# A change to a kernel

A Trainium2 kernel in Tile. Each change is traced through the code before it is run; then its result is given, and at the end why.

## The inputs

From the reference program:

~~~python
D_MODEL = 1024
BATCH = 1
SEQ = 1024
DEPTH = 2
GRID_W = 64
CTX_LEN = 256
N_MOD = 6
EPS = 1e-6
ROPE_THETA = 10000.0
BLOCK = 128
CONV_DIM = 512
MLA_HEADS = 8
MLA_Q_LORA = 256
MLA_KV_LORA = 128
MLA_NOPE = 64
MLA_ROPE = 32
MLA_V = 64
SWA_HEADS = 16
SWA_KV_HEADS = 4
SWA_HEAD_DIM = 64
WINDOW = 128
N_EXPERTS = 16
EC_CAPACITY = 2
D_FF_EXPERT = 1024
AB_SPLITS = [CONV_DIM, 2 * CONV_DIM, 3 * CONV_DIM, 3 * CONV_DIM + MLA_Q_LORA, 3 * CONV_DIM + MLA_Q_LORA + MLA_KV_LORA]
AB_IN = 3 * CONV_DIM + MLA_Q_LORA + MLA_KV_LORA + MLA_ROPE
AB_OUT = CONV_DIM + MLA_HEADS * MLA_V
SWA_QKV = (SWA_HEADS + 2 * SWA_KV_HEADS) * SWA_HEAD_DIM
N_EVEN = (DEPTH + 1) // 2
N_ODD = DEPTH // 2
kernel_name = "hybrid_dit_conv_mla_swa_ecmoe"
_drawn_inputs = setup_inputs
def setup_inputs(seed: int = 0) -> dict:
    key = jax.random.key(seed)
    ks = jax.random.split(key, 32)
    nrm = jax.random.normal
    D, F, E = D_MODEL, D_FF_EXPERT, N_EXPERTS
    f32 = jnp.float32
    return {
        "x": nrm(ks[0], (BATCH, SEQ, D), f32),
        "c": nrm(ks[1], (BATCH, D), f32),
        "ctx": nrm(ks[2], (BATCH, CTX_LEN, D), f32),
        "c_ctx": nrm(ks[3], (D,), f32),
        "mod_w": nrm(ks[4], (DEPTH, D, N_MOD * D), f32) * (0.5 * D ** -0.5),
        "mod_b": nrm(ks[5], (DEPTH, N_MOD * D), f32) * 0.01,
        "norm1_g": 1.0 + 0.01 * nrm(ks[6], (DEPTH, D), f32),
        "norm2_g": 1.0 + 0.01 * nrm(ks[7], (DEPTH, D), f32),
        "ab_w_in": nrm(ks[8], (N_EVEN, D, AB_IN), f32) * D ** -0.5,
        "conv_w": nrm(ks[9], (N_EVEN, 3, CONV_DIM), f32) * 3 ** -0.5,
        "conv_b": nrm(ks[10], (N_EVEN, CONV_DIM), f32) * 0.01,
        "mla_q_norm_g": 1.0 + 0.01 * nrm(ks[11], (N_EVEN, MLA_Q_LORA), f32),
        "mla_w_uq": nrm(ks[12], (N_EVEN, MLA_Q_LORA, MLA_HEADS * (MLA_NOPE + MLA_ROPE)), f32) * MLA_Q_LORA ** -0.5,
        "mla_kv_norm_g": 1.0 + 0.01 * nrm(ks[13], (N_EVEN, MLA_KV_LORA), f32),
        "mla_w_ukv": nrm(ks[14], (N_EVEN, MLA_KV_LORA, MLA_HEADS * (MLA_NOPE + MLA_V)), f32) * MLA_KV_LORA ** -0.5,
        "ab_w_out": nrm(ks[15], (N_EVEN, AB_OUT, D), f32) * AB_OUT ** -0.5,
        "swa_w_qkv": nrm(ks[16], (N_ODD, D, SWA_QKV), f32) * D ** -0.5,
        "swa_sink": nrm(ks[17], (N_ODD, SWA_HEADS), f32) * 0.5,
        "swa_w_out": nrm(ks[18], (N_ODD, SWA_HEADS * SWA_HEAD_DIM, D), f32) * (SWA_HEADS * SWA_HEAD_DIM) ** -0.5,
        "router_w": nrm(ks[19], (DEPTH, D, E), f32) * D ** -0.5,
        "exp_w_gate": nrm(ks[20], (DEPTH, E, D, F), f32) * D ** -0.5,
        "exp_w_up": nrm(ks[21], (DEPTH, E, D, F), f32) * D ** -0.5,
        "exp_w_down": nrm(ks[22], (DEPTH, E, F, D), f32) * F ** -0.5,
        "final_g": 1.0 + 0.01 * nrm(ks[23], (D,), f32),
    }
def setup_inputs(seed=0):
    import zlib
    import numpy as np
    out = dict(_drawn_inputs(seed))
    spreads = {}
    factors = {'ctx': 8.452,
     'mod_b': 4.027,
     'norm1_g': 22.716,
     'norm2_g': 64.0,
     'conv_b': 200.0,
     'mla_q_norm_g': 200.0,
     'mla_w_uq': 10.469,
     'mla_kv_norm_g': 200.0,
     'swa_sink': 8.0,
     'final_g': 200.0,
     'c_ctx': 3.152,
     'mla_w_ukv': 3.641,
     'swa_w_qkv': 2.741,
     'swa_w_out': 2.749}
    for name, (base, spread) in spreads.items():
        noise = np.random.default_rng([zlib.crc32(name.encode()), seed]).standard_normal(out[name].shape)
        drawn = base * np.exp(spread * noise) if base else spread * noise
        out[name] = __import__('jax').numpy.asarray(drawn.astype(out[name].dtype))
    for name, factor in factors.items():
        out[name] = (out[name] * factor).astype(out[name].dtype)
    return out
~~~

## The kernel

This version passes the check below. Parts that the changes do not touch are left out, as marked.

~~~python
import numpy as np
from contextlib import ExitStack, contextmanager
import concourse.bass as bass
from concourse import mybir
from concourse._compat import with_exitstack
from concourse.masks import make_identity
F32 = mybir.dt.float32
QUEUES = {mybir.EngineType.PE, mybir.EngineType.Activation, mybir.EngineType.DVE, mybir.EngineType.Pool, mybir.EngineType.SP}
F32R = mybir.dt.float32r
BF16 = mybir.dt.bfloat16
I32 = mybir.dt.int32
U32 = mybir.dt.uint32
# ... lines 13 to 17 left out
D = 1024
NX = 1024
NC = 256
NT = NX + NC
TC = NC // 128
TX = NX // 128
TT = NT // 128
E = 16
# ... lines 26 to 56 left out
def hybrid_block_kernel(ctx, tc, A, out, dbg=None, upto=99):
# ... lines 58 to 75 left out
        bufs, banks = cur["tags"][tag]
# ... lines 77 to 104 left out
    def rstd(pool_, ss, n, dim, tag):
# ... lines 106 to 108 left out
        dve.tensor_scalar(v, ss, 1.0 / dim, EPS, op0=ALU.mult, op1=ALU.add)
        dve.tensor_scalar(y.bitcast(I32), v.bitcast(I32), -0.5, 1597463007.0, op0=ALU.mult, op1=ALU.add)
        for _ in range(3):
            dve.tensor_tensor(t, y, y, op=ALU.mult)
            dve.tensor_tensor(t, t, v, op=ALU.mult)
            dve.tensor_scalar(t, t, -0.5, 1.5, op0=ALU.mult, op1=ALU.add)
            dve.tensor_tensor(y, y, t, op=ALU.mult)
        return y
    def load_bcast(dst, src, offset, n):
        sp.dma_start(dst, _ap(src, offset, [[0, 128], [1, n]]))
# ... lines 119 to 124 left out
    def scale_rows(pool_, l, s, i, g):
        t = mod_bcast(pool_, l, s, i, f"A{i}_{s}")
        dve.scalar_tensor_tensor(t, t, 1.0, g, op0=ALU.add, op1=ALU.mult)
# ... lines 128 to 169 left out
    def layer0_mixer():
        rs = ExitStack()
        with sbuf("l0h") as hp, psum("l0p", A=(4, 1), B=(2, 1), C=(2, 1)):
            hT = [[hp.tile([128, 8, 256], F32R, name=f"hT{g}_{i}") for i in range(2)] for g in range(5)]
            with sbuf("l0x") as xp:
                ssx = xp.tile([128, TT], F32, name="ssx")
# ... lines 176 to 178 left out
                for t in range(TT):
                    xt = xp.tile([128, D], F32, tag="xt", bufs=TT, name="xt")
                    sp.dma_start(xt, A["xin"][t * 128:(t + 1) * 128, :])
                    xts.append(xt)
                ng = xp.tile([128, D], F32, name="ng")
                load_bcast(ng, A["norm1_g"], 0, D)
                A1, B1 = {}, {}
                for s in (1, 0):
                    A1[s] = scale_rows(xp, 0, s, 1, ng)
                    B1[s] = mod_bcast(xp, 0, s, 0, f"B1_{s}")
                rx = {}
                for t in range(TT):
                    s = 1 if t < TC else 0
                    h = xp.tile([128, D], F32, tag="h", bufs=2, name="h")
                    act.activation(h, xts[t], AF.Square, accum_out=ssx[:, t:t + 1])
                    if t % 2:
                        rx[t - 1] = rstd(xp, ssx[:, t - 1:t + 1], 2, D, "rx")
                for t in range(TT):
# ... lines 197 to 209 left out
            with sbuf("l0w") as wp:
# ... lines 211 to 218 left out
                        raw = wp.tile([128, 4, n], F32, tag="raw", bufs=2, name="raw")
# ... lines 220 to 226 left out
                for j in range(4):
# ... lines 228 to 240 left out
                    for g in range(5):
                        sl = slice(g * 256, (g + 1) * 256)
# ... lines 243 to 245 left out
                    for zo, yo, n in zc:
                        yy = y[:, yo:yo + n]
                        dve.tensor_scalar(yy, z[:, zo - 1:zo - 1 + n], cw[:, j, 0:1], None, op0=ALU.mult)
                        dve.scalar_tensor_tensor(yy, z[:, zo:zo + n], cw[:, j, 1:2], yy, op0=ALU.mult, op1=ALU.add)
                        dve.scalar_tensor_tensor(yy, z[:, zo + 1:zo + 1 + n], cw[:, j, 2:3], yy, op0=ALU.mult, op1=ALU.add)
                    for g in range(5):
                        sl = slice(g * 256, (g + 1) * 256)
                        dve.scalar_tensor_tensor(y[:, sl], y[:, sl], cw[:, j, 3:4], proj(0, g), op0=ALU.add, op1=ALU.mult)
# ... lines 254 to 271 left out
                load_bcast(glat[:, :256], A["mla_q_norm_g"], 0, 256)
                load_bcast(glat[:, 256:], A["mla_kv_norm_g"], 0, 128)
# ... lines 274 to 277 left out
                for t in range(TT):
# ... lines 279 to 286 left out
                    ss = wp.tile([128, 2], F32, tag="ssl", bufs=2, name="ssl")
                    act.activation(junk, p[:, :256], AF.Square, accum_out=ss[:, 0:1])
                    act.activation(junk[:, :128], p[:, 256:384], AF.Square, accum_out=ss[:, 1:2],
                                   scale=float(np.sqrt(2.0)))
                    r = rstd(wp, ss, 2, 256, "rl")
# ... lines 292 to 310 left out
                    ts = slice(t * 128, (t + 1) * 128)
# ... lines 312 to 317 left out
        with sbuf("l0a") as ap_:
            qtok = [ap_.tile([128, 8, 96], F32, name=f"qtok{t}") for t in range(TT)]
            V = [ap_.tile([128, 8, 2, 64], F32R, name=f"V{t}") for t in range(TT)]
            wk = [ap_.tile([128, 512], F32R, name=f"wk{i}") for i in range(2)]
            with sbuf("l0q") as qp, psum("l0v", A=(4, 1)):
# ... lines 323 to 336 left out
                for t in range(TT):
                    ts = slice(t * 128, (t + 1) * 128)
# ... lines 339 to 344 left out
                    for c in range(2):
# ... lines 346 to 349 left out
                        act.activation(qt[:, c * 4:(c + 1) * 4, :], p.rearrange("p (h d) -> p h d", d=96), AF.Copy, scale=sc)
# ... lines 351 to 362 left out
                if "q0" in dbg:
                    for t in range(TT):
# ... lines 365 to 369 left out
            with sbuf("l0b") as bp, psum("l0s", S=(2, 2), M=(1, 1), T=(2, 1), O=(1, 1)):
                qT = {}
                class Pair:
# ... lines 373 to 406 left out
                    def eM(self, u):
                        nm = self.bias(u)
                        act.activation(self.P[u][:, self.nk - 256:self.nk], self.Mb[:, u * 256:u * 256 + 256], AF.Exp,
                                       bias=nm, accum_out=self.sm[u][:, 0:1])
                    def e(self, u):
                        if self.g:
                            nm = self.bias(u)
                            act.activation(self.P[u][:, :1024], self.Sb[u], AF.Exp, bias=nm, accum_out=self.sm[u][:, 1:2])
# ... lines 415 to 419 left out
                    def T(self, u, c):
# ... lines 421 to 429 left out
                        us = slice(u * 128, (u + 1) * 128)
# ... lines 431 to 460 left out
                class Head:
                    def K(self, h, j):
# ... lines 463 to 474 left out
                        if j in (1, 3, 4):
                            t0 = {1: 0, 3: 4, 4: 8}[j]
                            n = min(4, TT - t0)
# ... lines 478 to 480 left out
                            ts = slice(t0 * 128, (t0 + n) * 128)
# ... lines 482 to 493 left out
                with tc.manual_schedule():
# ... lines 495 to 515 left out
    class Weights:
# ... lines 517 to 532 left out
        def tile(self, shape):
            p, bufs = self.raws[self.turn]
            self.turn = (self.turn + 1) % len(self.raws)
            return p.tile(shape, F32, tag="raw", bufs=bufs, name="raw")
        def load(self, n=1):
            for src in self.todo[:n]:
                raw = self.tile([128, src.shape[0] // 128, src.shape[1]])
                sp.dma_start(raw, src.rearrange("(k p) f -> p k f", p=128))
                self.raw.append(raw)
            del self.todo[:n]
        def parts(self, raw, eng=None):
            wh, wl = [self.split.tile(list(raw.shape), F32R, tag=t, bufs=4, name=t) for t in ("wh", "wl")]
            act.copy(wh, raw)
            (eng or dve).tensor_sub(wl, raw, wh.bitcast(F32))
            return raw, wh, wl
        def convert(self, n, eng=None):
            for _ in range(n):
                self.ready.append(self.parts(self.raw.pop(0), eng))
        def get(self):
            if not self.ready:
                if not self.raw:
                    self.load()
                self.convert(1)
            return self.ready.pop(0)
    class OutWeights:
        def __init__(self, name, w_dram, bufs):
            self.st = ExitStack()
            self.pool = self.st.enter_context(sbuf(name))
            self.w_dram, self.bufs, self.raw = w_dram, bufs, []
            self.close = self.st.close
        def load(self, n):
            for c in range(len(self.raw), n):
                raw = self.pool.tile([128, 2, D], F32, tag="raw", bufs=self.bufs, name="raw")
                sp.dma_start(raw, self.w_dram[c * 256:(c + 1) * 256, :].rearrange("(k p) f -> p k f", p=128))
                self.raw.append(raw)
        def get(self, c):
            self.load(c + 1)
            return self.raw[c]
    class Out:
        def __init__(self, l, w_out, res_x, res_c, h2x_, acc_x_, W, wp):
            self.l, self.w_out, self.W, self.wp = l, w_out, W, wp
            self.src = lambda t: res_c(t) if t < TC else res_x(t - TC)
            self.acc = lambda t: (acc_c.rearrange("(t j) n -> t (j n)", j=4)[t * 128:(t + 1) * 128, :] if t < TC
                                  else acc_x_[(t - TC) * 128:(t - TC + 1) * 128, :])
            self.h2 = lambda t: (h2c[t * 128:(t + 1) * 128, :] if t < TC else h2x_[(t - TC) * 128:(t - TC + 1) * 128, :])
            self.wh, self.wl, self.mods, self.lg = [], [], {}, {}
            self.rr = {s: wp.tile([128, TX], F32, name=f"rr{s}") for s in range(2)}
        def weights(self, c):
            _, h_, l_ = self.W.parts(self.w_out.get(c))
            self.wh.append(h_)
            self.wl.append(l_)
        def gate(self, s):
# ... lines 585 to 599 stand in the diff
            self.i = t if t < TC else t - TC
        def load_y(self):
            self.yT = self.wp.tile([128, 8, 128], F32, tag="yT", bufs=2, name="yT")
            sp.dma_start(self.yT, yTd[:, :, self.t * 128:self.t * 128 + 128].rearrange("k p t -> p k t"))
        def load_x(self):
            self.xt = self.wp.tile([128, D], F32, tag="xt", bufs=2, name="xt")
            sp.dma_start(self.xt, self.o.src(self.t))
        def hi(self):
            self.yh, self.yl = [self.wp.tile([128, 8, 128], F32R, tag=n, bufs=2, name=n) for n in ("yh", "yl")]
            act.copy(self.yh, self.yT)
        def lo(self):
            dve.tensor_sub(self.yl, self.yT, self.yh.bitcast(F32))
        def M(self, n, ks):
            o, ns = self.o, slice(n * 512, (n + 1) * 512)
            if 0 in ks:
                self.pp[n] = bank("A", "pw")
            for k in ks:
                for a, b in ((self.yh, o.wl), (self.yh, o.wh), (self.yl, o.wh)):
                    pe.matmul(self.pp[n], a[:, k], b[k // 2][:, k % 2, ns], start=(k == 0 and b is o.wl),
                              stop=(k == 7 and a is self.yl))
                    yield
        def xn(self, n):
            if n == 0:
                self.x = self.wp.tile([128, D], F32, tag="xn", bufs=2, name="xn")
                self.ss = self.wp.tile([128, 2], F32, tag="ss", bufs=2, name="ss")
            ns = slice(n * 512, (n + 1) * 512)
            dve.tensor_tensor(self.x[:, ns], self.pp[n], self.o.mods[self.s][0][:, ns], op=ALU.mult)
            dve.tensor_add(self.x[:, ns], self.x[:, ns], self.xt[:, ns])
        def keep(self):
            sp.dma_start(self.o.acc(self.t), self.x)
        def sq(self, n):
            if n == 0:
                self.h = self.wp.tile([128, D], F32, tag="h2", bufs=2, name="h2")
            ns = slice(n * 512, (n + 1) * 512)
            act.activation(self.h[:, ns], self.x[:, ns], AF.Square, accum_out=self.ss[:, n:n + 1])
        def norm(self):
            r = self.o.rr[self.s][:, self.i:self.i + 1]
            v, y, t = [self.wp.tile([128, 1], F32, tag=n, bufs=2, name=n) for n in ("nv", "ny", "nt")]
            dve.tensor_scalar(v, self.ss[:, 0:1], self.ss[:, 1:2], D * EPS, op0=ALU.add, op1=ALU.add)
            dve.tensor_scalar(y.bitcast(I32), v.bitcast(I32), -0.5, 1597463007.0, op0=ALU.mult, op1=ALU.add)
            c = 1.0
            for _ in range(3):
                dve.scalar_tensor_tensor(t, y, v, y, op0=ALU.mult, op1=ALU.mult)
                dve.scalar_tensor_tensor(y, t, -3.0 / (c * c), y, op0=ALU.add, op1=ALU.mult)
                c = -0.5 * c ** 3
            dve.tensor_scalar(r, y, c * float(D) ** 0.5, None, op0=ALU.mult)
        def mul(self):
            dve.scalar_tensor_tensor(self.h, self.x, self.o.rr[self.s][:, self.i:self.i + 1], self.o.mods[self.s][1],
                                     op0=ALU.mult, op1=ALU.mult)
        def add(self):
            dve.tensor_add(self.h, self.h, self.o.mods[self.s][2])
        def store(self):
            sp.dma_start(self.o.h2(self.t), self.h)
        def T(self, b):
            self.pt[b] = bank("B", "pxT")
            for j in range(4):
                pe.transpose(self.pt[b][:, j * 128:(j + 1) * 128], self.x[:, (b * 4 + j) * 128:(b * 4 + j + 1) * 128], ident)
        def copy(self, b):
            if b == 0:
                self.xT = self.wp.tile([128, 8, 128], F32, tag="xT", bufs=1, name="xT")
            act.copy(self.xT[:, b * 4:b * 4 + 4, :], self.pt[b].rearrange("p (k t) -> p k t", t=128))
        def R(self):
            lg = self.o.lg
            if self.s not in lg:
                lg[self.s] = bank("C", "lg")
            c0 = self.i * E
            for k in range(8):
                pe.matmul(lg[self.s][:, c0:c0 + E], self.xT[:, k], router[self.o.l, self.s][0][:, k], start=k == 0, stop=k == 7)
    def mixer_out(l, w_out, res_x, res_c, h2x_, acc_x_, routed, W):
        with sbuf("ow") as wp, psum("owp", A=(4, 1), B=(2, 1), C=(2, 1)), tc.manual_schedule(engines=QUEUES):
            o = Out(l, w_out, res_x, res_c, h2x_, acc_x_, W, wp)
            tiles = [OutTile(o, t) for t in list(range(TC, TT)) + ([0, 1] if l == 0 else [])]
            def run(g):
                for _ in g:
                    pass
            def take(g, n):
                for _ in range(n):
                    next(g, None)
            tiles[0].load_y()
# ... lines 679 to 685 stand in the diff
            tiles[0].hi()
            tiles[0].lo()
            for c in range(1, 4):
                o.weights(c)
            def steps(j):
                x, y, z = tiles[j], tiles[j - 1] if j else None, tiles[j + 1] if j + 1 < len(tiles) else None
                if j + 2 < len(tiles):
                    tiles[j + 2].load_y()
                if y:
                    y.xn(1)
                    y.keep()
                    y.sq(1)
                if z:
                    z.load_x()
                    if z.s not in o.mods:
                        o.gate(z.s)
                m0, m1 = x.M(0, range(8)), x.M(1, range(8))
                if j == 0:
                    for k in range(0, 8, 2):
                        yield from x.M(0, range(k, k + 2))
                        yield from x.M(1, range(k, k + 2))
                    x.xn(0)
                    x.sq(0)
                    z.hi()
                    z.lo()
                    x.T(0)
                    x.copy(0)
                    return
                for _ in range(9):
# ... lines 715 to 721 stand in the diff
                    yield
                y.R()
# ... lines 724 to 730 stand in the diff
                for _ in range(9):
                    next(m1)
# ... lines 733 to 758 stand in the diff
                    W.load(W.first)
            if l == 0:
                rest = steps(8)
                take(rest, 15)
                def more():
                    yield from rest
                    yield from steps(9)
                    yield from last(tiles[9])
            else:
                rest = last(tiles[7])
                next(rest)
                def more():
                    yield from rest
            fill = more()
            for _ in route_x(wp, o.lg[0], o.rr[0], l, tk, routed):
# ... lines 774 to 782 stand in the diff
            pool.dma_start(dbg[f"xm{l}"][NC:], acc_x_)
    def load_routers(tag, l, ss):
        with sbuf("rtr") as p:
            rw = p.tile([128, 8, E], F32, name="rw")
            sp.dma_start(rw, A["router_w"][l].rearrange("(k p) e -> p k e", p=128))
            for s in ss:
                rows = p.tile([24, 128], F32, tag="rrow", bufs=2, name="rrow")
                for i, r in enumerate((mod_row(l, s, 4), A["norm2_g"][l], mod_row(l, s, 3))):
                    sp.dma_start(rows[i * 8:i * 8 + 8, :], r.rearrange("(k p) -> k p", p=128))
                pc = bank(tag, "prc")
                pe.transpose(pc[:, :24], rows, ident[:24, :24])
                c = p.tile([128, 3, 8], F32, tag="rcol", bufs=2, name="rcol")
                act.copy(c, pc[:, :24].rearrange("p (r k) -> p r k", k=8))
                dve.scalar_tensor_tensor(c[:, 0], c[:, 0], 1.0, c[:, 1], op0=ALU.add, op1=ALU.mult)
                ra = rp.tile([128, 8, E], F32, tag="rA", bufs=2, name="rA")
                dve.tensor_tensor(ra, rw, c[:, 0].unsqueeze(2).to_broadcast([128, 8, E]), op=ALU.mult)
                pb = bank(tag, "prb")
                for k in range(8):
                    pe.matmul(pb[:, :E], c[:, 2, k:k + 1].to_broadcast([128, 128]), rw[:, k], start=k == 0, stop=k == 7)
                rb = rp.tile([128, E], F32, tag="rB", bufs=2, name="rB")
                act.copy(rb, pb[:, :E])
                router[l, s] = ra, rb
    def softmax_experts(wp, lg, rr, nt, l, s):
        W = [128, nt, E]
        lv = lg[:, :nt * E].rearrange("p (t e) -> p t e", e=E)
        m = wp.tile([128, nt], F32, tag=f"rm{s}", name="rm")
        aff = wp.tile(W, F32, tag=f"raff{s}", name="raff")
        dve.tensor_tensor(aff, lv, rr[:, :nt].unsqueeze(2).to_broadcast(W), op=ALU.mult)
        yield
        dve.tensor_tensor(aff, aff, router[l, s][1].unsqueeze(1).to_broadcast(W), op=ALU.add)
        yield
        dve.reduce_max(m, aff, axis=AX.X)
        yield
        dve.tensor_tensor(aff, aff, m.unsqueeze(2).to_broadcast(W), op=ALU.subtract)
        act.activation(aff, aff, AF.Exp)
        yield
        dve.reduce_sum(m, aff, axis=AX.X)
        yield
        dve.reciprocal(m, m)
        yield
        dve.tensor_tensor(aff, aff, m.unsqueeze(2).to_broadcast(W), op=ALU.mult)
        yield
        return aff
    def route_ctx(wp, lg, rr):
        cap = 2 * NC // E
        g = softmax_experts(wp, lg, rr, TC, 0, 1)
        while True:
            try:
                next(g)
            except StopIteration as done:
                aff = done.value
                break
        work = [wp.tile([E, NC], F32, tag="cwork", bufs=2, name="work") for i in range(2)]
        p = bank("B", "paf")
        for j in range(TC):
            pe.transpose(p[:E, j * 128:(j + 1) * 128], aff[:, j, :], ident)
        act.copy(work[0], p[:E, :NC])
        val = wp.tile([E, cap], F32, name="cval")
        ids = wp.tile([E, cap], U32, name="cids")
        for r in range(cap // 8):
            rs8 = slice(r * 8, r * 8 + 8)
            w, w2 = work[r % 2], work[(r + 1) % 2]
            dve.max(val[:, rs8], w)
            if r < cap // 8 - 1:
                dve.match_replace(w2, val[:, rs8], w, -1.0)
            dve.max_index(ids[:, rs8], val[:, rs8], w)
        idf = wp.tile([E, cap], F32, name="cidf")
        dve.tensor_copy(idf, ids)
        p = bank("B", "pidx")
        gi = rp.tile([128, E], I32, tag="cgi", name="cgi")
        gv = rp.tile([128, E], F32, tag="cgv", name="cgv")
        gg = rp.tile([128, 4], I32, tag="cgg", name="cgg")
        for j in range(4):
            js = slice(32 * j, 32 * j + 32)
            pe.matmul(p[js, :E], idf, ident[:E, :E], start=True, stop=True)
            pe.matmul(p[js, E:2 * E], val, ident[:E, :E], start=True, stop=True)
        for j in range(4):
            js = slice(32 * j, 32 * j + 32)
            dve.tensor_scalar(gi[js, :], p[js, :E], 4.0, float(j), op0=ALU.mult, op1=ALU.add)
            dve.tensor_copy(gg[js, :], p[js, j:E:4])
        dve.tensor_copy(gv, p[:, E:2 * E])
        return gi, gv, gg
    def route_x(wp, lg, rr, l, tk, routed):
        aff = yield from softmax_experts(wp, lg, rr, TX, l, 0)
# ... lines 867 to 872 left out
        for r in range(16):
            rs8 = slice(r * 8, r * 8 + 8)
# ... lines 875 to 884 left out
        dve.tensor_scalar(pair[:, :, 1].bitcast(I32), ids, tk[:, 417:418], None, op0=ALU.add)
# ... lines 886 to 927 left out
        dve.tensor_scalar(cm, val, tc_, None, op0=ALU.is_gt, op1=ALU.add, accum_out=g)
        yield
        dve.tensor_scalar(cm, val, tc_, None, op0=ALU.is_equal, op1=ALU.add, accum_out=q)
# ... lines 931 to 934 left out
        dve.tensor_scalar(x1, p[:, 0:1], -1.0, 128.0, op0=ALU.mult, op1=ALU.add)
# ... lines 936 to 945 left out
        dve.scalar_tensor_tensor(ind, p[:, 144:256], -2048.0, ind, op0=ALU.add, op1=ALU.mult)
# ... lines 947 to 957 left out
        routed[0] = look_up
    def load_gates2(l, p):
        cg2 = None
        g2 = mod_bcast(p, l, 0, 5, "g2")
        if l == 0:
            cg2 = p.tile([128, 256], F32, name="cg2")
            for j in range(4):
                sp.dma_start(cg2[32 * j:32 * j + 32, :],
                             modr[0, 1, 5 * D + j * 256:5 * D + (j + 1) * 256].partition_broadcast(32))
        return g2, cg2
    class Last:
        def __init__(self, p):
            self.pool = p
            self.pick = p.tile([128, NX], F32R, name="pick")
            self.idf = p.tile([128, 1], F32, name="idf")
            self.yh, self.yl = [p.tile([128, D], F32R, name=n) for n in ("lyh", "lyl")]
        def choose(self, gi, tokens):
            load_bcast(tokens, A["tokens"], 0, NX)
            pool.tensor_copy(self.idf, gi)
            pool.tensor_scalar(self.pick, tokens, self.idf, None, op0=ALU.is_equal)
        def spread(self, t, tag):
            pp = []
            for n in range(2):
                ns = slice(n * 512, (n + 1) * 512)
                p = bank(tag, "plast")
                pe.matmul(p, self.pick[:, t * 128:(t + 1) * 128], self.yl[:, ns], start=True, stop=False)
                pe.matmul(p, self.pick[:, t * 128:(t + 1) * 128], self.yh[:, ns], start=False, stop=True)
                pp.append(p)
            return pp
    def moe(l, h2x_, acc_x_, routed, W, gates2, extra, last, then=None):
        gi, gv = {}, {}
        with sbuf("moe") as mp, psum("mop", A=(4, 1), B=(2, 1), C=(2, 1)):
            g2, cg2 = gates2
            if l == 0:
                cgi, cgv, cgg = routed[1]
            def prep(e):
                xg = mp.tile([128, D], F32, tag="xg", bufs=2, name="xg")
                gi[e], gv[e] = routed[0](e)
                pool.indirect_dma_start(out=xg, out_offset=None, in_=h2x_,
                                        in_offset=bass.IndirectOffsetOnAxis(ap=gi[e], axis=0))
                xh = mp.tile([128, 8, 128], F32R, tag="xh", bufs=2, name="xh")
                xl = mp.tile([128, 8, 128], F32R, tag="xl", bufs=2, name="xl")
                for b, p in enumerate(transposes8(xg)):
                    bs = slice(b * 4, b * 4 + 4)
                    hilo(xh[:, bs, :], xl[:, bs, :], p.rearrange("p (k t) -> p k t", t=128))
                return xh, xl
            def prep_ctx(e):
                cx = mp.tile([128, D], F32, tag="cx", name="cx")
                pool.indirect_dma_start(out=cx, out_offset=None, in_=h2c,
                                        in_offset=bass.IndirectOffsetOnAxis(ap=cgg[:, e // 4:e // 4 + 1], axis=0))
                cT = mp.tile([128, 8, 128], F32, tag="cT", bufs=1, name="cT")
                for b, p in enumerate(transposes8(cx)):
# ... lines 1010 to 1017 stand in the diff
                hh, hl = [], []
                if l == 0:
                    chT = mp.tile([128, 8, 32], F32, tag="chT", bufs=2, name="chT")
                for n in range(2):
                    pg, pu = bank("A", "pg"), bank("A", "pu")
                    pcg = bank("C", "pcg")[:, :256] if l == 0 else None
                    for c in range(2):
                        gr, gh, gl = W.get()
                        ur, uh, ul = W.get()
                        for j in range(4):
                            k = c * 4 + j
                            pe.matmul(pg, xh[:, k], gl[:, j], start=k == 0, stop=False)
                            pe.matmul(pg, xh[:, k], gh[:, j], start=False, stop=False)
                            pe.matmul(pu, xh[:, k], ul[:, j], start=k == 0, stop=False)
                            pe.matmul(pu, xh[:, k], uh[:, j], start=False, stop=False)
                            pe.matmul(pg, xl[:, k], gh[:, j], start=False, stop=k == 7)
                            pe.matmul(pu, xl[:, k], uh[:, j], start=False, stop=k == 7)
                        if l == 0:
                            for j in range(4):
                                k = c * 4 + j
                                for q in range(4):
                                    w = (gr, ur)[q // 2]
                                    pe.matmul(pcg[q * 32:q * 32 + 32, :], cT[:, k, es], w[:, j, (q % 2) * 256:(q % 2) * 256 + 256],
                                              start=k == 0, stop=k == 7)
                    sil = mp.tile([128, 512], F32, tag="sil", bufs=2, name="sil")
                    hid = mp.tile([128, 512], F32, tag="hid", bufs=2, name="hid")
                    act.activation(sil, pg, AF.Silu)
                    dve.tensor_tensor(hid, sil, pu, op=ALU.mult)
                    (p,) = transposes8(hid, 4)
                    hh.append(mp.tile([128, 4, 128], F32R, tag="hh", bufs=4, name="hh"))
                    hl.append(mp.tile([128, 4, 128], F32R, tag="hl", bufs=4, name="hl"))
                    hilo(hh[n], hl[n], p.rearrange("p (k t) -> p k t", t=128))
                    if l == 0:
                        csl = mp.tile([64, 256], F32, tag="csl", bufs=1, name="csl")
                        cuc = mp.tile([64, 256], F32, tag="cuc", bufs=1, name="cuc")
                        act.copy(cuc, pcg[64:128, :])
                        act.activation(csl, pcg[:64, :], AF.Silu)
                        dve.tensor_tensor(csl, csl, cuc, op=ALU.mult)
                        p = bank("B", "pct")
                        for j in range(2):
                            pe.transpose(p[:, j * 64:(j + 1) * 64], csl[:, j * 128:(j + 1) * 128], ident[:64, :64])
                        act.copy(chT[:, n * 4:n * 4 + 4, :].rearrange("p (c j) t -> p j c t", j=2),
                                 p[:, :128].rearrange("p (j c t) -> p j c t", j=2, c=2))
                if e == E - 1:
                    last.choose(gi[e], mp.tile([128, NX], F32, tag="xg", bufs=2, name="tokens"))
                if e + 1 < E:
                    xT = prep(e + 1)
                    if l == 0 and (e + 1) % 4 == 0:
                        cT = prep_ctx(e + 1)
                wd = [W.get() for _ in range(4)]
                if e == E - 1 and then:
                    then()
                def down():
                    pd = [bank("C", "pd") for _ in range(2)]
                    for k in range(8):
                        w = wd[k // 2]
                        for n in range(2):
                            ns = slice(n * 512, (n + 1) * 512)
                            pe.matmul(pd[n], hh[k // 4][:, k % 4], w[2][:, k % 2, ns], start=k == 0, stop=False)
                            pe.matmul(pd[n], hh[k // 4][:, k % 4], w[1][:, k % 2, ns], start=False, stop=False)
                        for n in range(2):
                            ns = slice(n * 512, (n + 1) * 512)
                            pe.matmul(pd[n], hl[k // 4][:, k % 4], w[1][:, k % 2, ns], start=False, stop=k == 7)
                    yo = mp.tile([128, D], F32, tag="yo", bufs=1, name="yo")
                    for n in range(2):
                        ns = slice(n * 512, (n + 1) * 512)
                        dve.scalar_tensor_tensor(yo[:, ns], pd[n], gv[e], g2[:, ns], op0=ALU.mult, op1=ALU.mult)
                        if e == E - 1:
                            hilo(last.yh[:, ns], last.yl[:, ns], yo[:, ns])
                    if e < E - 1:
                        pool.indirect_dma_start(out=acc_x_, out_offset=bass.IndirectOffsetOnAxis(ap=gi[e], axis=0),
                                                in_=yo, in_offset=None, compute_op=ALU.add)
                def down_ctx():
# ... lines 1091 to 1097 left out
                    pool.indirect_dma_start(out=acc_c, out_offset=bass.IndirectOffsetOnAxis(ap=cgi[:, e:e + 1], axis=0),
                                            in_=yc, in_offset=None, compute_op=ALU.add)
# ... lines 1100 to 1107 left out
            W.less(mp)
    def layer1_mixer(st1, last, load_qkv, w_qkv, cols, x_first):
        with sbuf("l1w") as wp, psum("l1p", A=(4, 1), B=(2, 1), C=(2, 1)):
# ... lines 1111 to 1120 left out
            class Tile:
                def __init__(self, t):
                    self.t, self.s, self.pp = t, 1 if t < TC else 0, {}
                    self.rows = slice((t - TC) * 128, (t - TC + 1) * 128)
# ... lines 1125 to 1142 left out
                def add(self):
                    if not self.s:
                        for n in range(2):
                            ns = slice(n * 512, (n + 1) * 512)
                            dve.tensor_add(self.xt[:, ns], self.pl[n], self.xt[:, ns])
                        sp.dma_start(x1[self.rows, :], self.xt)
                    if "xo0" in dbg:
                        pool.dma_start(dbg["xo0"][self.t * 128:(self.t + 1) * 128, :], self.xt)
                def sq(self):
                    self.xr = wp.tile([128, D], F32, tag="xr", bufs=2, name="xr")
                    self.ss = wp.tile([128, 1], F32, tag="ss", bufs=3, name="ss")
                    act.activation(self.xr, self.xt, AF.Square, accum_out=self.ss)
                def norm(self):
                    r = rstd(wp, self.ss, 1, D, "r")
                    act.activation(self.xr, self.xt, AF.Copy, scale=r[:, 0:1])
# ... lines 1158 to 1161 left out
                def parts(self):
                    for b in range(2):
                        bs = slice(b * 4, b * 4 + 4)
                        h = wp.tile([128, 4, 128], F32, tag="h", bufs=2, name="h")
                        for k in range(4):
                            act.activation(h[:, k], self.pt[b][:, k * 128:(k + 1) * 128], AF.Identity,
                                           scale=cols[:, 2 + self.s, b * 4 + k:b * 4 + k + 1],
# ... lines 1169 to 1171 left out
                def M(self, steps, *cols_):
                    if 0 in steps:
                        for c in cols_:
                            self.pp[c] = bank("A", "pqkv")
                    for k in steps:
                        for c in cols_:
                            cc = slice(c * 512, (c + 1) * 512)
                            mm3(self.pp[c], self.hh[:, k], self.hl[:, k], wh[k][:, cc], wl[k][:, cc], k == 0, k == 7)
# ... lines 1180 to 1190 left out
                def kv(self):
                    ks = wp.tile([128, 2, 4, 64], F32, tag="ks", bufs=2, name="ks")
                    act.copy(ks, self.pp[2].rearrange("p (i h d) -> p i h d", i=2, d=64))
                    rows = slice(self.t * 128, (self.t + 1) * 128)
# ... lines 1195 to 1201 left out
                def q(self, c):
# ... lines 1203 to 1206 left out
                    self.rope(self.qs[:, c * 8:(c + 1) * 8, :], self.pp[c].rearrange("p (h d) -> p h d", d=64), 8, 2)
                    if c == 1:
                        sp.dma_start(qd[self.rows, :], self.qs.rearrange("p h d -> p (h d)"))
            tiles = [Tile(t) for t in (2, 3, 4, 5, 6, 7, 8, 0, 9, 1)]
            with tc.manual_schedule(engines=QUEUES):
                x, y = tiles[:2]
                for z in tiles[:4]:
# ... lines 1214 to 1217 left out
                x.add()
# ... lines 1219 to 1222 left out
                x.norm()
# ... lines 1224 to 1231 left out
                y.add()
# ... lines 1233 to 1236 left out
                y.norm()
# ... lines 1238 to 1240 left out
                for j in range(TT):
                    x = tiles[j]
                    x1_, x2 = tiles[j + 1:j + 2], tiles[j + 2:j + 3]
# ... lines 1244 to 1249 left out
                    for y in tiles[j + 4:j + 5]:
# ... lines 1251 to 1259 left out
                    if j:
                        x.M(range(8), 2)
                        tiles[j - 1].q(1)
                    for y in x2:
                        y.add()
                        y.sq()
                        y.norm()
# ... lines 1267 to 1279 left out
        with sbuf("l1a") as ap_, sbuf("l1k", side="right") as kp, psum("l1s", S=(2, 2), B=(2, 1), O=(1, 1), R=(1, 1)):
            kT = [ap_.tile([128, 4, NT], F32R, name=f"k1T{i}") for i in range(2)]
            V = []
            for t in range(TT):
# ... lines 1284 to 1292 left out
                ts = slice(t * 128, (t + 1) * 128)
# ... lines 1294 to 1304 left out
            load_bcast(sinkb, A["swa_sink"], 0, 16)
# ... lines 1306 to 1315 left out
            class Unit:
# ... lines 1317 to 1351 left out
                def e(self, h):
                    P = self.P[h] = ap_.tile([128, 640], F32, tag="P", bufs=5, name="P1")
                    act.activation(P[:, :self.nk], self.Sb[h][:, NC:NC + self.nk], AF.Exp, bias=self.nm[:, h:h + 1],
                                   accum_out=self.sm[:, h:h + 1])
# ... lines 1356 to 1419 left out
            with tc.manual_schedule():
# ... lines 1421 to 1440 left out
    with ExitStack() as st:
        raws = st1.enter_context(sbuf("raw0", side="right"))
        split = st.enter_context(sbuf("split0", side="right"))
        W = Weights(0, [(raws, 5)] * 5, split)
        W.first = 5
        gates2 = load_gates2(0, split)
        routed = {}
        mixer_out(0, pre, lambda t: A["xin"][NC + t * 128:NC + (t + 1) * 128, :],
                  lambda t: A["xin"][t * 128:(t + 1) * 128, :], h2x, acc_x, routed, W)
# ... lines 1450 to 1455 left out
        for s in range(2):
            dve.scalar_tensor_tensor(cols[:, 2 + s], cols[:, 2 + s], 1.0, cols[:, 4], op0=ALU.add, op1=ALU.mult)
# ... lines 1458 to 1460 left out
            raw = raws.tile([128, 1536], F32, tag="raw", bufs=5, name="raw1")
# ... lines 1462 to 1466 left out
            raw = raws.tile([128, 2, D], F32, tag="raw", bufs=5, name="x_first")
# ... lines 1468 to 1471 left out
        moe(0, h2x, acc_x, routed, W, gates2, 2, last, ahead)
# ... lines 1473 to 1477 left out
    with ExitStack() as st:
        ring = st.enter_context(sbuf("ring1", side="right"))
        W = Weights(1, [(ring, 3)] * 3 + [(pre.pool, 4)] * 4, ring)
        W.first = 7
        gates2 = load_gates2(1, ring)
        routed = {}
        mixer_out(1, pre, lambda t: x1[t * 128:(t + 1) * 128, :], None, h2x1, acc_x1, routed, W)
        with sbuf("fin") as fp:
            last = Last(fp)
            moe(1, h2x1, acc_x1, routed, W, gates2, 2, last)
            with psum("finp", F=(8, 1)):
                xts = []
                for t in range(0, TX, 2):
                    x2 = W.tile([128, 2, D])
                    pool.dma_start(x2, acc_x1[t * 128:(t + 2) * 128, :].rearrange("(t p) n -> p t n", p=128))
                    xts += [x2[:, 0], x2[:, 1]]
                both = W.tile([128, 2, D])
                fg, junk = both[:, 0], both[:, 1]
                load_bcast(fg, A["final_g"], 0, D)
                ss = fp.tile([128, TX], F32, name="ss")
                r = {}
                for t in range(TX):
                    for n, p in enumerate(last.spread(t, "F")):
                        ns = slice(n * 512, (n + 1) * 512)
                        dve.tensor_add(xts[t][:, ns], p, xts[t][:, ns])
                    act.activation(junk, xts[t], AF.Square, accum_out=ss[:, t:t + 1])
                    if t % 4 == 3:
                        r[t // 4] = rstd(fp, ss[:, t - 3:t + 1], 4, D, "r")
                for t in range(TX):
                    rt = r[t // 4][:, t % 4:t % 4 + 1]
                    if t % 4 == 1:
                        act.activation(xts[t], xts[t], AF.Copy, scale=rt)
# ... lines 1510 to 1525 left out
def _layout(i):
# ... lines 1527 to 1529 left out
    for n in ("mod_w", "mod_b", "norm1_g", "norm2_g", "router_w", "exp_w_gate", "exp_w_up", "exp_w_down", "final_g"):
# ... lines 1531 to 1553 left out
    same = e[:, None] == e[None, :]
# ... lines 1555 to 1563 left out
    arrays, A = {}, {}
    for name, a in _layout({k: np.asarray(v) for k, v in inputs.items()}).items():
        arrays[f"in_{name}_dram"] = a
        A[name] = nc.dram_tensor(f"in_{name}_dram", a.shape, mybir.dt.from_np(a.dtype), kind="ExternalInput").ap()
# ... lines 1568 to 1572 left out
~~~

## The check

Each version is built for the chip and then run in the instruction-level simulator with its race detector on. The run must end, and the outputs must be finite and agree with the reference within bounds. A version can fail by a data race, a semaphore race, a deadlock, NaN or inf, wrong values, a read of memory that it has not written, or a refusal by the build. The simulator fills memory that was never written with NaN and refuses most reads of bytes that still belong to an earlier tile. Tile gives a tile its slot at its first write; tiles of one tag take their slots in the order in which the code first writes them, while other ready work may be reordered; a deadlock over slots is found when the kernel is built. The race detector takes semaphore waits and drains, with what follows from them, as order. Queue order serves between TensorE's matmuls and transposes, except in the row-tile case below; on another engine it does not order a compute instruction's write after an earlier compute instruction's read, whatever the distance. It also counts as data races, when nothing orders them, two engines on one PSUM bank and 32-partition quadrant, reads included; two matmuls from different row tiles of one tiling mode into one bank and quadrant; and two Pool instructions in which different Q7 cores both read or both write the same 16 partitions, the cores being counted from each operand's start partition. A wait on an engine's compute instruction covers its earlier compute instructions. Most reads of SBUF or PSUM bytes last written under another tensor's name are refused, padding included.

## Change 1, to the kernel above

~~~diff
--- before.py
+++ after.py
@@ -585,15 +585,16 @@
             g1 = self.wp.tile([128, D], F32, tag="g1", bufs=2 - self.l, name="g1")
             sp.dma_start(g1, mod_row(self.l, s, 2).partition_broadcast(128))
             self.mods[s] = [g1]
-        def scale(self, s):
-            ng = self.wp.tile([128, D], F32, tag="h2", bufs=2, name="ng2")
-            load_bcast(ng, A["norm2_g"], self.l * D, D)
+        def scale_load(self, s):
+            self.ng = self.wp.tile([128, D], F32, tag="h2", bufs=2, name="ng2")
+            load_bcast(self.ng, A["norm2_g"], self.l * D, D)
             for i, n in ((4, "A2"), (3, "B2")):
                 r = self.wp.tile([128, D], F32, tag=n, name=n)
                 sp.dma_start(r, mod_row(self.l, s, i).partition_broadcast(128))
                 self.mods[s].append(r)
+        def scale(self, s):
             A2 = self.mods[s][1]
-            dve.scalar_tensor_tensor(A2, A2, 1.0, ng, op0=ALU.add, op1=ALU.mult)
+            dve.scalar_tensor_tensor(A2, A2, 1.0, self.ng, op0=ALU.add, op1=ALU.mult)
     class OutTile:
         def __init__(self, o, t):
             self.o, self.wp, self.t, self.s, self.pp, self.pt = o, o.wp, t, 1 if t < TC else 0, {}, {}
@@ -679,7 +680,7 @@
             tiles[0].load_x()
             o.gate(0)
             tiles[1].load_y()
-            o.scale(0)
+            o.scale_load(0)
             tk = wp.tile([128, 418], F32, name="tk")
             sp.dma_start(tk, A["route"])
             o.weights(0)
@@ -715,7 +716,8 @@
                     next(m0)
                     yield
                 y.T(1)
-                y.norm()
+                if not y.s:
+                    y.norm()
                 y.copy(1)
                 for _ in range(5):
                     next(m0)
@@ -724,7 +726,10 @@
                 yield
                 if z:
                     z.hi()
-                y.mul()
+                if not y.s:
+                    if j == 1:
+                        o.scale(0)
+                    y.mul()
                 yield from m0
                 x.xn(0)
                 x.sq(0)
@@ -733,26 +738,28 @@
                     yield
                 x.T(0)
                 x.copy(0)
-                y.add()
-                y.store()
-                if y.t == TT - 1 and x.s:
-                    o.scale(1)
                 if z:
                     z.lo()
+                if not y.s:
+                    y.add()
+                    y.store()
+                    if x.s:
+                        o.scale_load(1)
                 yield from m1
             def last(y):
                 y.xn(1)
                 y.keep()
                 y.sq(1)
                 y.T(1)
-                y.norm()
+                if not y.s:
+                    y.norm()
                 y.copy(1)
                 y.R()
                 yield
-                y.mul()
-                y.add()
-                y.store()
-                yield
+                if not y.s:
+                    y.mul()
+                    y.add()
+                    y.store()
             for j in range(8):
                 run(steps(j))
                 if j == 1:
@@ -774,9 +781,16 @@
                 next(fill, None)
             run(fill)
             W.load(4)
-            W.convert(4, pool)
+            W.convert(2, pool)
             if l == 0:
+                for y in tiles[8:]:
+                    y.norm()
                 routed[1] = route_ctx(wp, o.lg[1], o.rr[1])
+                o.scale(1)
+                for y in tiles[8:]:
+                    y.mul()
+                    y.add()
+                    y.store()
         if f"xm{l}" in dbg:
             if l == 0:
                 pool.dma_start(dbg["xm0"][:NC], acc_c.rearrange("(t j) n -> t (j n)", j=4))
@@ -1010,8 +1024,9 @@
                     act.copy(cT[:, b * 4:b * 4 + 4, :], p.rearrange("p (k t) -> p k t", t=128))
                 return cT
             W.more([(mp, extra)] * extra)
-            xT = prep(0)
-            cT = prep_ctx(0) if l == 0 else None
+            with tc.manual_schedule(engines=QUEUES):
+                xT = prep(0)
+                cT = prep_ctx(0) if l == 0 else None
             for e in range(E):
                 xh, xl = xT
                 es = slice((e % 4) * 32, (e % 4) * 32 + 32)
~~~

### Trace

1. The hunks, in order.
- `scale` is split. `scale_load(s)` takes `self.ng` (tag "h2", bufs=2) and tags "A2" and "B2" and issues their DMAs. `scale(s)` does the DVE `A2 = (A2 + 1) * self.ng`.
- Before the loop, `o.scale(0)` becomes `o.scale_load(0)`.
- In `steps`, `y.norm()` runs only for `not y.s`. `y.mul()` likewise, with `o.scale(0)` before it at j == 1.
- In `steps`, `y.add(); y.store()` run only for `not y.s` and move after `z.lo()`. If `x.s`, `o.scale_load(1)` follows.
- In `last`, norm, mul, add and store are guarded and one `yield` goes.
- In the tail, `W.convert(4, pool)` becomes 2. For l == 0, `tiles[8:]` are normed, `route_ctx` runs, `o.scale(1)` follows, then mul, add and store for each of these tiles.
- In `moe`, the first `prep(0)` and `prep_ctx(0)` go under `tc.manual_schedule(engines=QUEUES)`.

2. The start of the split: who writes and reads `self.ng` and A2 for s = 0? `scale_load(0)` writes ng, A2 and B2 by sync DMA; `scale(0)` reads ng and A2 on DVE. `self.mods[0]` was `[g1]` after `o.gate(0)`, so the appends make index 1 = A2 and index 2 = B2, as `mul` and `add` use them. The first reader of the scaled A2 is `y.mul()` at j == 1, directly after `o.scale(0)`. All operands are [128, 1024] fp32 in SBUF, legal for VectorE. Tile places the waits on the DMAs.

3. Slots of tag "h2" for the first trips, two in number. Users in code order: ng for s = 0 (use 0); tile 0's `self.h`, taken in `sq(0)` at j = 0 (use 1); tile 1's `self.h`, taken in `x.sq(0)` at j = 1 (use 2). Does use 2 find a slot? ng's last access is `o.scale(0)`, which stands before `x.sq(0)` of j = 1 and on DVE needs nothing from tile 1. ng's slot is released and use 2 takes it. This trip is sound.

4. A middle trip, j = 4. y = `tiles[3]`, s = 0, so norm, mul, add and store run. Tile 4's `self.h` takes the slot that tile 2 left, whose `store` stood in trip j = 3. Tile 3's slot is freed by its `store` later in j = 4, for tile 5 in trip 5. Putting `z.lo()` before `y.add()` only swaps two independent DVE instructions. `z.lo()` reads `yT` and `yh` of tile 5, written in the same step and earlier. Two slots suffice.

5. The end of the list at l == 0. `tiles` holds t = 2..9 at indices 0..7, then t = 0 and t = 1 at indices 8 and 9, both with s = 1.
- j = 8: x = `tiles[8]`, y = `tiles[7]`. `x.sq(0)` takes an "h2" slot for tile 8 (use 9), the one tile 6 left. Tile 7 (use 8) is stored later in this trip. Then `x.s` is 1 and `o.scale_load(1)` takes the slot of tile 7 for ng (use 10), after that store.
- Now the two slots hold tile 8's `self.h` and the second ng.
- j = 9: x = `tiles[9]`, y = `tiles[8]`. With y.s = 1 there is no norm, mul, add or store. Then `x.sq(0)` calls `self.wp.tile([128, D], F32, tag="h2", bufs=2, name="h2")` (use 11), and its first write is the ACT Square into `self.h[:, 0:512]`.

6. Which instruction frees a slot for use 11? Two candidates exist.
- Tile 8's `self.h`: its accessors include `mul` (writes it), `add` and `store`. These now stand only in the tail, after `run(fill)`, `routed[1] = route_ctx(...)` and `o.scale(1)`.
- The second ng: its last accessor is `o.scale(1)`, `dve.scalar_tensor_tensor(A2, A2, 1.0, self.ng, ...)`, also in the tail after `route_ctx`.
In the old code `o.scale(1)` both loaded and read ng inside j = 8, so ng's slot was free before tile 9's `sq(0)`. The split removes that release from this place.

7. Can `o.scale(1)` still run before tile 9's Square? Its data would allow it: ng and A2 come only from DMA. The order, however, is that of the code, because all of `mixer_out` is inside `tc.manual_schedule(engines=QUEUES)`, and QUEUES names all five engines, DVE included. On DVE, `o.scale(1)` follows `y.norm()` of `tiles[9]`. That norm begins with `dve.tensor_scalar(v, self.ss[:, 0:1], self.ss[:, 1:2], ...)`, and `self.ss[:, 0:1]` is the `accum_out` of the very Square of tile 9 that waits for the slot. The VectorE queue is strict FIFO in the Trainium skill's PSUM page, so a stalled norm holds `o.scale(1)` behind it.

8. The cycle, closed: tile 9's Square (n = 0) waits for the release of ng or of tile 8's h; ng's release waits for `o.scale(1)`; that waits on DVE behind tile 9's norm; that waits for tile 9's Square. Tile 8's release is no way out: its `mul` reads A2 as scaled by `o.scale(1)` and stands later still. Could a third slot exist? All three printed "h2" uses give bufs=2. Could tile 9 avoid a new slot? `sq` with n == 0 always takes one. A slot cycle of this kind is found when the kernel is built.

9. "A2" and "B2" for s = 1: `scale_load(1)` needs s = 0's pair free. Their last readers are `tiles[7].mul()` and `tiles[7].add()` in trip 8, both before it. Even with one slot each, this closes.

10. The other rings of the tail. "xn" has two slots, held by tiles 8 and 9; no later tile takes one, so the late `mul` still reads live `self.x`. "ss" is the same: two slots, two tiles. "nv", "ny" and "nt" have two slots each and each norm ends its own use. `rr[1]` columns 0 and 1 are written by the two norms before `route_ctx` reads `rr[:, :2]`.

11. `W.convert(2, pool)`: four raws loaded, two converted. `get` calls `convert(1)` when `ready` is empty and `raw` is not, so the remaining parts are made on demand, in list order. No shape changes.

12. `last` loses its second `yield`; the callers use `next(rest)` once and `run`, and `next(fill, None)` tolerates an early end. At l == 1 every tile has s = 0, so `o.scale_load(1)` and the tail's norms never run, and layer 1 has no such slot cycle.

13. In `moe`, program order for `prep(0)` and `prep_ctx(0)` keeps each gather before its transposes and each transpose before its copies. Parts of `look_up` are left out; the printed lines show no reversed dependence.

14. Weighing: the only fault found is the "h2" cycle at the end of layer 0, and it is met before any data is computed, as a slot deadlock at build. It rests on `manual_schedule` holding DVE to code order; only a free reordering that lifted `o.scale(1)` ahead of the norms would escape it. Forecast: the build finds a deadlock.

Verdict before the run: it deadlocks (chance of passing: 5 in 100).

### Result

The version deadlocked.

~~~text
DeadlockException: Deadlock detected!
Tile h2_8734 (needed by I-8735, InstActivation from kernel.py::635) is waiting for a slot of tag 'h2' (without tag= or offset=, a tile's tag is its name) of pool 'ow' (bufs=2); all of that tag's slots are held by h2_8587, ng2_8618.
Tile raw_8856 (needed by I-8857, InstDMACopy from kernel.py::540) is waiting for a slot of tag 'raw' (without tag= or offset=, a tile's tag is its name) of pool 'raw0' (bufs=5); all of that tag's slots are held by raw_7865, raw_7867, raw_7869, raw_7871, raw_7873.
If the tiles on a line above must be live at the same time, raise bufs= for their tag or give some of them another tag.
  line 1584, in kernel: with _tile.TileContext(nc) as tc:
~~~

## Trying a fix

Steps 6 to 8 found the first line's cycle: `h2_8734` is tile 9's Square, `h2_8587` tile 8's `h`, `ng2_8618` the second `ng`. Calling `o.scale(1)` in trip 9, before `x.sq(0)`, frees `ng` without a third slot. The second line shows a slip the trace missed. `raw_8856` waits for one of five `raw` slots, filled by `W.load(W.first)`. At layer 0 a raw is also read by the `pcg` matmuls as `gr` or `ur`. These need `cT`, gathered from `h2c`, which the deferred `y.store()` calls write. The change put those stores behind `W.load(4)` on SP, held to code order: load waits for matmul, matmul for gather, gather for store, store for load. So `W.load(4)` must follow the stores.

~~~diff
--- before.py
+++ after.py
@@ -731,4 +731,6 @@
                         o.scale(0)
                     y.mul()
+                else:
+                    o.scale(1)
                 yield from m0
                 x.xn(0)
@@ -781,5 +783,4 @@
                 next(fill, None)
             run(fill)
-            W.load(4)
             W.convert(2, pool)
             if l == 0:
@@ -787,9 +788,9 @@
                     y.norm()
                 routed[1] = route_ctx(wp, o.lg[1], o.rr[1])
-                o.scale(1)
                 for y in tiles[8:]:
                     y.mul()
                     y.add()
                     y.store()
+            W.load(4)
         if f"xm{l}" in dbg:
             if l == 0:
~~~

Trip 9 is the only step with `y.s` set, so `o.scale(1)` runs once, after its loads; tiles 8 and 9 then hold the two slots. The stores no longer stand behind blocked loads. `W.convert(2, pool)` still finds raws, since five or seven were loaded. No space is added. The remaining risk is the left-out `look_up` under the new manual schedule. A pass is likely. Chance of passing: 84 in 100.

The patched version passed the check.

The patched version passed; it was not run on a chip. The patch cures the slot cycle and gives up part of the deferral: `o.scale(1)` goes back from the tail to trip 9. Moving `W.load(4)` was not run alone. "The second line shows a slip" says too much: that load waits for `moe` in any case, and the cycle through the stores follows from the code. The `look_up` risk concerned left-out lines.

## Why change 1 failed

Under `tc.manual_schedule(engines=QUEUES)` each queue keeps code order, so the instruction that releases a slot may not stand behind work that waits for that slot. The rule comes from the code and the message. Before the change, `scale` loaded and read ng in trip 8, and tile 8's `mul`, `add` and `store` stood in trip 9, so nothing was held into the tail.

The load's wait is no fault by itself: a conversion does not end a raw tile's use at layer 0, where `w = (gr, ur)[q // 2]` still feeds matmuls of `moe`, and the load has to wait for them wherever it stands. The rule is that nothing those matmuls need may follow the load on a sync queue that is held to code order. Before the change all stores of `mixer_out` stood ahead of the load. The second cycle follows from the code and was not run on its own.

On a chip. The build stops while the instructions are being ordered, so no program exists and nothing reaches a chip.

The trace in hindsight. The forecast was right, by the true cause; steps 5 to 8 decided it, and the named holders confirm it. Step 8's count in "All three printed "h2" uses give bufs=2" holds only if the removed line of the old `scale` is counted: the version itself has two such calls, in `scale_load` and `sq`. Step 11 is false in "four raws loaded, two converted": `W.first = 5` raws already fill the five slots at layer 0, four more are asked for, and the two conversions free none, so all four loads must wait for `moe`. The step missed that these loads stand before the tail's stores on the sync queue, so step 14's "the only fault found" leaves out a second cycle. The result settles the doubt in step 14 about a reordering that lifts `o.scale(1)`. The patched version has neither obstacle.

To carry over. When a change under a manual schedule moves the last read of a pool tile later, count the slots of its tag at each following first write, and check whether the releasing instruction stands behind the waiting one in queue order. Do the same count for a load that stands before moved stores on one queue, with every later reader of the tiles that hold its slots.
